# A change to a kernel

A Trainium2 kernel in raw Bass. Each change is traced through the code before it is run; then its result is given, and at the end why.

## The inputs

From the reference program:

~~~python
D_MODEL = 1024
BATCH = 1
SEQ = 512
DEPTH = 2
CHUNK = 64
HEAD_DIM = 64
N_HEADS = (D_MODEL // 2) // HEAD_DIM
N_KV_HEADS = N_HEADS // 4
Q_PER_KV = N_HEADS // N_KV_HEADS
ATTN_WIDTH = N_HEADS * HEAD_DIM
KV_WIDTH = N_KV_HEADS * HEAD_DIM
WINDOW = 128
WINDOW_CHUNKS = WINDOW // CHUNK
POOL_WINDOWS = (2, 4, 8, 16)
POOL_GROUPS = len(POOL_WINDOWS)
POOL_WIDTH = D_MODEL // 2
POOL_GROUP_DIM = POOL_WIDTH // POOL_GROUPS
D_FF = ((8 * D_MODEL // 3 + 255) // 256) * 256
IN_WIDTH = ATTN_WIDTH + 2 * KV_WIDTH + POOL_WIDTH + 2 * D_MODEL
ROPE_THETA = 10000.0
EPS = 1e-6
N_ADA = 9
kernel_name = "hybrid_swa_sink_pool_macaron_adaln"
_drawn_inputs = setup_inputs
def setup_inputs(seed: int = 0) -> dict:
    key = jax.random.key(seed)
    ks = jax.random.split(key, 20)
    f32 = jnp.float32
    def nrm(k, shape, scale):
        return jax.random.normal(k, shape, f32) * scale
    x = nrm(ks[0], (BATCH, SEQ, D_MODEL), 1.0)
    c = nrm(ks[1], (BATCH, D_MODEL), 1.0)
    start = jax.random.randint(ks[2], (BATCH, 1), 0, 64, dtype=jnp.int32) * CHUNK
    positions = start + jnp.arange(SEQ, dtype=jnp.int32)[None, :]
    return {
        "x": x,
        "c": c,
        "positions": positions,
        "w_ada": nrm(ks[3], (DEPTH, D_MODEL, N_ADA * D_MODEL), 0.5 * D_MODEL ** -0.5),
        "b_ada": nrm(ks[4], (DEPTH, N_ADA * D_MODEL), 0.02),
        "norm_g": 1.0 + nrm(ks[5], (DEPTH, 3, D_MODEL), 0.05),
        "w_ff1_up": nrm(ks[6], (DEPTH, D_MODEL, 2 * D_FF), D_MODEL ** -0.5),
        "w_ff1_down": nrm(ks[7], (DEPTH, D_FF, D_MODEL), D_FF ** -0.5),
        "w_in": nrm(ks[8], (DEPTH, D_MODEL, IN_WIDTH), D_MODEL ** -0.5),
        "q_norm_g": 1.0 + nrm(ks[9], (DEPTH, HEAD_DIM), 0.05),
        "k_norm_g": 1.0 + nrm(ks[10], (DEPTH, HEAD_DIM), 0.05),
        "sinks": nrm(ks[11], (DEPTH, N_HEADS), 0.5),
        "w_pool_grp": nrm(ks[12], (DEPTH, POOL_GROUPS, POOL_GROUP_DIM, POOL_GROUP_DIM), POOL_GROUP_DIM ** -0.5),
        "pool_scale": 1.0 + nrm(ks[13], (DEPTH, POOL_WIDTH), 0.1),
        "w_attn_o": nrm(ks[14], (DEPTH, ATTN_WIDTH, D_MODEL), ATTN_WIDTH ** -0.5),
        "w_pool_o": nrm(ks[15], (DEPTH, POOL_WIDTH, D_MODEL), POOL_WIDTH ** -0.5),
        "w_out": nrm(ks[16], (DEPTH, D_MODEL, D_MODEL), D_MODEL ** -0.5),
        "w_ff2_up": nrm(ks[17], (DEPTH, D_MODEL, 2 * D_FF), D_MODEL ** -0.5),
        "w_ff2_down": nrm(ks[18], (DEPTH, D_FF, D_MODEL), D_FF ** -0.5),
    }
def setup_inputs(seed=0):
    import zlib
    import numpy as np
    out = dict(_drawn_inputs(seed))
    spreads = {}
    factors = {'norm_g': 2.914, 'q_norm_g': 8.0, 'k_norm_g': 8.0, 'sinks': 8.0}
    for name, (base, spread) in spreads.items():
        noise = np.random.default_rng([zlib.crc32(name.encode()), seed]).standard_normal(out[name].shape)
        drawn = base * np.exp(spread * noise) if base else spread * noise
        out[name] = __import__('jax').numpy.asarray(drawn.astype(out[name].dtype))
    for name, factor in factors.items():
        out[name] = (out[name] * factor).astype(out[name].dtype)
    return out
~~~

## The kernel

This version passes the check below. Parts that the changes do not touch are left out, as marked.

~~~python
from contextlib import ExitStack
import numpy as np
import concourse.bass as bass
from concourse import mybir
F32 = mybir.dt.float32
F32R = mybir.dt.float32r
I32 = mybir.dt.int32
ALU = mybir.AluOpType
ACT = mybir.ActivationFunctionType
AX_X = mybir.AxisListType.X
P = 128
D = 1024
S = 512
DEPTH = 2
CHUNK = 64
N_CHUNKS = S // CHUNK
HEAD = 64
N_HEADS = 8
N_KV = 2
QPK = N_HEADS // N_KV
POOL_WINDOWS = (2, 4, 8, 16)
PAD = max(POOL_WINDOWS)
D_FF = 2816
N_ADA = 9
EPS = 1e-6
ROPE_THETA = 10000.0
KT = D // P
JT = S // P
HALF_FT = D_FF // P // 2
# ... lines 30 to 35 left out
STAGE_SLOTS, BANKS = 3, 5
STAGE_W = HALF_FT * 2 * P
HI_W = HALF_FT * P
AHEAD = 3
# ... lines 40 to 45 stand in the diff
T_GA = T_P + len(POOL_WINDOWS)
T_GP = T_GA + KT
T_Y = T_GP + KT
T_OUT = T_Y + 2 * KT
MIX_TILES = T_OUT + KT
MIX_LOADS = ([(t, 2) for t in range(0, T_GA, 2)]
# ... lines 52 to 58 left out
LOADED = 128
V_ORDER = (2, 3, 4, 5, 6, 7, 8, 0, 1)
C_ADA, C_NORM, C_POOL, C_QG, C_KG = 0, N_ADA * KT, N_ADA * KT + 3 * KT, N_ADA * KT + 3 * KT + 4, N_ADA * KT + 3 * KT + 5
N_ROWS = C_KG + 1
ADA_SLOTS = 3
# ... lines 64 to 68 left out
SQ = 32
ADA_SUMS = D // SQ
# ... lines 71 to 73 left out
FH = S // 2
HX = KT + 2
XS_SLOTS = 8
SUM_K, SPREAD_K, SUM_B_K, SPREAD_B_K = 4, 4, 1, 5
U_STEPS = 2 * KT
# ... lines 79 to 81 left out
SOFT = 7 * N_CHUNKS
def soft_a(a):
    return 7 * a + 4
# ... lines 85 to 93 stand in the diff
ROUND = 12582912.0
SIN_MAX = 3.1415925
def shape_constants():
    k = np.zeros((P, K_W), np.float32)
# ... lines 98 to 103 stand in the diff
    for g, w in enumerate(POOL_WINDOWS):
        k[:, K_CNT + g * PAD:K_CNT + (g + 1) * PAD] = 1.0 / np.minimum(np.arange(PAD) + 1, w)
    return k
def trunk(nc, x, c, positions, w_ada, b_ada, norm_g, w_ff1_up, w_ff1_down, w_in, q_norm_g, k_norm_g,
          sinks, w_pool_grp, pool_scale, w_attn_o, w_pool_o, w_out, w_ff2_up, w_ff2_down, consts, out):
    ctx = ExitStack()
    with ctx:
        place = [nc.sbuf_base + (-nc.sbuf_base) % 64]
        def region(nbytes):
            at = place[0]
            place[0] += nbytes + (-nbytes) % 32
            return at
        def at(name, shape, dt, offset):
            return nc.alloc_sbuf_tensor_at(name, shape, dt, offset=offset)
# ... lines 118 to 126 left out
        r_misc = region(7 * KB2)
        stage = [at(f"stage{s}", [P, STAGE_W], F32, r_stage + s * STAGE_W * 4) for s in range(STAGE_SLOTS)]
        w_lo = [at(f"w_lo{s}", [P, STAGE_W], F32R, r_stage + s * STAGE_W * 4) for s in range(STAGE_SLOTS)]
        w_hi = [at(f"w_hi{s}", [P, HI_W], F32R, r_hi + s * HI_W * 4) for s in range(BANKS)]
        x_t = at("x_t", [P, KT, S], F32, r_x)
        u_hi = at("u_hi", [P, KT, S], F32R, r_u)
        u_lo = at("u_lo", [P, KT, S], F32R, r_u + KT * KB2)
# ... lines 134 to 141 left out
        ada_block = [at(f"ada_block{i}", [P, KT, BLOCK_W], F32, block_at[i]) for i in range(2 * BLOCKS)]
# ... lines 143 to 147 left out
        silu = at("silu", [P, 2, S], F32, r_g)
        prod = at("prod", [P, 2, S], F32, r_g + 2 * KB2)
        xs = at("xs", [P, XS_SLOTS, FH], F32, r_g + 4 * KB2)
# ... lines 151 to 174 left out
        block_rows = [at(f"block_rows{i}", [P, P], F32, r + 4 * KB2 + i * P * 4) for i in range(2)]
        consts_s = at("consts_s", [P, K_W], F32, region(K_W * 4))
        ones = at("ones", [P, 1], F32, region(32))
        rows = at("rows", [P, DEPTH, P], F32, r_g)
        c_rows = at("c_rows", [KT, P], F32, r_g + DEPTH * P * 4)
# ... lines 180 to 185 stand in the diff
        sink_all = at("sink_all", [P, DEPTH, 4], F32, region(DEPTH * 16))
        neg_sink = at("neg_sink", [P, 4], F32, region(32))
        c_act = at("c_act", [P, KT], F32, region(KT * 4))
        ada_sum = at("ada_sum", [P, N_ADA * KT], F32, region(N_ADA * KT * 4))
        shift_b = at("shift_b", [P, 3, 2, KT], F32, region(6 * KT * 4))
        gate_v = at("gate_v", [P, KT], F32, region(KT * 4))
        scale = at("scale", [P, 3, KT], F32, region(3 * KT * 4))
# ... lines 193 to 205 left out
        ident = consts_s[:, K_ID:K_ID + P]
# ... lines 207 to 211 left out
        bank = [ctx.enter_context(nc.psum_tensor(f"bank{i}", [P, S], F32)) for i in range(BANKS)]
        ps5, ps6, ps7 = [ctx.enter_context(nc.psum_tensor(f"ps{i}", [P, S], F32)) for i in (5, 6, 7)]
# ... lines 214 to 227 stand in the diff
        hi_ready = sem("hi_ready")
        lo_ready = sem("lo_ready")
        tile_done = sem("tile_done")
        product_ready = sem("product_ready")
# ... lines 232 to 240 left out
        xs_ready = sem("xs_ready")
        u_hi_ready = sem("u_hi_ready")
        u_lo_ready = sem("u_lo_ready")
# ... lines 244 to 262 left out
        pads_zeroed = sem("pads_zeroed")
# ... lines 264 to 281 left out
        c_turned = sem("c_turned")
        x_kept = sem("x_kept")
        x_kept_act = sem("x_kept_act")
        x_squared = sem("x_squared")
# ... lines 286 to 291 stand in the diff
        act_step = sem("act_step")
        rows_turned = sem("rows_turned")
        stored = sem("stored")
        def tiles_before(l, i, half=0):
            return l * TILES + (0, 2 * FF_TILES, 2 * FF_TILES + MIX_TILES)[i] + half * FF_TILES
        def loads_before(l, i, half=0):
            per = (0, 2 * FF_LOADS, 2 * FF_LOADS + len(MIX_LOADS))
            return l * (LOADS // STAGE_SLOTS) + per[i] // STAGE_SLOTS + half * (FF_LOADS // STAGE_SLOTS)
        def x_before(l, i, half=0):
# ... lines 301 to 305 left out
        def pieces_before(l, i, half=0):
# ... lines 307 to 311 left out
        def turns_before(l, i, half=0):
            return 5 * l + (0, 3, 3)[i] + 2 * half
        def ff_pieces(l, i, half):
            if i == 0:
                return FF_ADA
            return (FF_ADA if l < DEPTH - 1 else KT) * (1 - half)
        def groups_before(l, i, half=0):
            return l * ADA_GROUPS + (0, 2 * FF_GROUPS, 2 * FF_GROUPS)[i] + half * FF_GROUPS
        CALLS = 7
# ... lines 321 to 324 left out
        DONE = BANKS + 1
# ... lines 326 to 328 left out
        def depth(kind, n):
            if kind == "ff":
# ... lines 331 to 336 stand in the diff
                    i += len(MIX_LOADS)
                else:
                    i, j = ff_load_of(n)
            else:
                i, j = MIX_LOAD_OF[n]
            return i % STAGE_SLOTS, i // STAGE_SLOTS + 1, j
        def stage_tile(t, kind, n):
            s, _, j = slot_of(kind, n)
            k = depth(kind, n)
# ... lines 346 to 351 stand in the diff
            return l * VEC_STEPS + 2 * i - 1
# ... lines 353 to 355 left out
        def _(sp):
            def ff_half(l, i, half, up, down):
# ... lines 358 to 360 left out
                for n in range(FF_LOADS):
                    s = n % STAGE_SLOTS
# ... lines 363 to 369 stand in the diff
                        up_load(up_v, l, half, n)
                    else:
# ... lines 372 to 378 stand in the diff
                assert sent == ff_pieces(l, i, half)
            def up_load(up_v, l, half, n):
                s = n % STAGE_SLOTS
                dst = stage[s][:, :].rearrange("p (k c) -> p k c", c=2 * P)
                at = (half * HALF_FT + n) * P
# ... lines 384 to 394 stand in the diff
                free = pieces_before(l, i, half) + a + 1 - ADA_SLOTS
# ... lines 396 to 402 stand in the diff
            def mix(l):
# ... lines 404 to 407 left out
                for n, (t, k) in enumerate(MIX_LOADS):
# ... lines 409 to 441 left out
                    else:
                        sp.dma_start(dst[:, :, :], out_v[l, :, :, (t - T_OUT) * P:(t - T_OUT + 2) * P]
                                     ).then_inc(loaded[s], LOADED)
                    if n == 0:
                        sp.dma_start(pool_w[:, :, :], w_pool_grp.rearrange("l g i o -> l i g o")[l]
                                     ).then_inc(pool_w_in, 16)
# ... lines 448 to 459 stand in the diff
                    ff_half(l, 0, half, w_ff1_up, w_ff1_down)
# ... lines 461 to 470 left out
        def _(pool):
            def low_part(kind, base, n):
                pool.wait_ge(hi_ready, base + n + 1)
                t = stage_tile(stage, kind, n)
                nc.gpsimd.tensor_tensor(stage_tile(w_lo, kind, n), t, hi_tile(n, depth(kind, n)),
                                        ALU.subtract).then_inc(lo_ready, 1)
            def window_sums(l, g):
# ... lines 478 to 481 left out
                for i in range(g + 1):
                    step = 1 << i
                    done = l * 10 + g * (g + 1) // 2 + i
                    if i:
                        pool.wait_ge(pool_step, done)
                    nc.gpsimd.tensor_tensor(pool_s[i % 2][:, PAD:], src[:, PAD:], src[:, PAD - step:PAD + S - step],
# ... lines 488 to 493 stand in the diff
                    for n in range(0 if l or half else START_TILES - AHEAD, FF_TILES):
                        low_part("ff", tiles_before(l, 0, half), n + AHEAD)
# ... lines 496 to 506 left out
                        low_part("ff", tiles_before(l, 2, half), n + AHEAD)
        @block.scalar
        def _(act):
# ... lines 510 to 528 left out
            def round_u(l, i):
                for q in range(U_STEPS):
# ... lines 531 to 533 left out
                    act.wait_ge(xs_ready, (l * 3 + i) * U_STEPS + q + 1)
                    nc.scalar.activation(u_hi[:, k, h * FH:(h + 1) * FH], xs[:, q % XS_SLOTS, :], ACT.Identity,
                                         bias=shift_b[:, i, 0, k:k + 1]).then_inc(u_hi_ready, 1)
# ... lines 537 to 542 stand in the diff
                        j = n // 2
# ... lines 544 to 550 stand in the diff
                    if l + i + half == 0 and n == 15:
                        act.wait_ge(setup_step, DEPTH + 8)
                        nc.scalar.activation(sin_t[:, :], angle[:, :], ACT.Sin).then_inc(act_step, 1)
# ... lines 554 to 577 left out
            def mix(l):
                tiles, loads = tiles_before(l, 1), loads_before(l, 1)
                for n in range(MIX_TILES):
# ... lines 581 to 617 left out
                    if n >= T_OUT:
# ... lines 619 to 667 stand in the diff
                for half in range(2):
# ... lines 669 to 680 left out
        def _(dve):
            def rsqrt_step(count, src, columns, over, step):
# ... lines 683 to 696 left out
                else:
# ... lines 698 to 704 stand in the diff
                count = vec_before(l, i)
# ... lines 706 to 829 left out
            def ff_half(l, i, half):
                tiles = tiles_before(l, i, half)
                count = products_before(l, i, half)
                for n in range(FF_TILES):
                    if n < 2 * HALF_FT and n % 2 == 1:
                        j = n // 2
                        dve.wait_ge(silu_ready, count + j + 1)
# ... lines 837 to 844 stand in the diff
                        nc.vector.tensor_tensor(h_lo[:, j, :], prod[:, j % 2, :], h_hi[:, j, :], ALU.subtract
# ... lines 846 to 1026 left out
            def angle_step(step):
# ... lines 1028 to 1037 left out
                elif step < 7:
                    ins = nc.vector.scalar_tensor_tensor(angle[:, :], turns[:, :], -(TWO_PI_1, TWO_PI_2, TWO_PI_3)[step - 4],
                                                         angle[:, :], ALU.mult, ALU.add)
# ... lines 1041 to 1074 stand in the diff
                nc.vector.tensor_copy(x_t[:, 4 * h:4 * h + 4, j * P:(j + 1) * P],
                                      bank[g % 4][:, :].rearrange("p (m f) -> p m f", f=P)).then_inc(x_kept, 1)
# ... lines 1077 to 1079 left out
            for l in range(DEPTH):
                dve.wait_ge(rows_turned, l + 1)
# ... lines 1082 to 1093 stand in the diff
                                        ).then_inc(setup_step, 1)
                nc.vector.tensor_tensor(cos_t[:, :], cos_t[:, :], cos_t[:, :], ALU.mult).then_inc(setup_step, 1)
                dve.wait_ge(setup_step, DEPTH + 10)
# ... lines 1097 to 1118 left out
                nc.vector.tensor_copy(out_rows[:, j, h * D // 2:(h + 1) * D // 2], out_bank(t)[:, :]
                                      ).then_inc(turned_kept, 1)
# ... lines 1121 to 1137 stand in the diff
            def u_parts():
                return lambda k: u_hi[:, k, :], lambda k: u_lo[:, k, :]
            def close_tiles(kind, l, i, rhs_hi, rhs_lo, x_count, between=None):
                n_tiles, e = (FF_TILES if kind == "ff" else MIX_TILES), event(l, i) + 1
# ... lines 1142 to 1180 left out
            def first_tiles(l, i, kind):
# ... lines 1182 to 1185 left out
                for h in range(2):
                    frames = slice(h * FH, (h + 1) * FH)
                    for k in range(KT):
# ... lines 1189 to 1195 left out
                        for n in range(FIRST):
                            last = mm(bank[n][:, frames], hi_tile(n, KT)[:, k, :], u_lo[:, k, frames], start=False,
                                      stop=(k == KT - 1))
                            if h and k == KT - 1:
                                last.then_inc(tile_done, 1)
                        if h == 0 and k == SUM_B_K:
# ... lines 1202 to 1207 stand in the diff
                x_count = x_before(l, i, half)
                def one(n):
                    if n < BANKS:
                        if l or i or half:
                            pe.wait_ge(x_updated, x_count + n - (BANKS - 1 if half == 0 else KT - 4))
                    elif n - BANKS < 2 * HALF_FT:
# ... lines 1214 to 1220 stand in the diff
                             before=(lambda k: pe.wait_ge(h_lo_ready, count + k + 1)) if n == 2 * HALF_FT else None)
# ... lines 1222 to 1334 left out
            def turn_x(j):
                pe.wait_ge(x_in[j], 16)
                for h in range(2):
                    g = 2 * j + h
                    if g >= 4:
                        pe.wait_ge(x_kept, g - 3)
                    for m in range(4):
# ... lines 1342 to 1394 stand in the diff
            for j in range(JT):
                turn_x(j)
            pe.wait_ge(consts_in, N_CONSTS)
            pe.wait_ge(pads_zeroed, 1)
# ... lines 1399 to 1417 stand in the diff
                close_tiles("ff", l, i, *h_parts(), x_before(l, i, 1), between)
# ... lines 1419 to 1431 left out
                    first_tiles(l, 0, "ff")
# ... lines 1433 to 1436 left out
                first_tiles(l, 2, "ff")
# ... lines 1438 to 1453 left out
~~~

## The check

Each version is built for the chip and then run in the instruction-level simulator with its race detector on. The run must end, and the outputs must be finite and agree with the reference within bounds. A version can fail by a data race, a semaphore race, a deadlock, NaN or inf, wrong values, a read of memory that it has not written, or a refusal by the build. The simulator fills memory that was never written with NaN and refuses most reads of bytes that still belong to an earlier tile.

## Change 1, to the kernel above

~~~diff
--- before.py
+++ after.py
@@ -40,6 +40,9 @@
 BLOCKS = 4
 BLOCK_W = D // BLOCKS
 START_TILES = 4
+UNITS = 5
+PLAIN = 4
+FIRST_ORDER = (0, 2, 1, 3)
 FF_TILES = 2 * HALF_FT + KT
 FF_LOADS = FF_TILES // 2
 T_K, T_V, T_P = 4, 5, 6
@@ -85,9 +88,10 @@
 HALF = HEAD // 2
 HEADS_W, HEADS_AT = 40, 8
 K_ID, K_HEADS, K_FREQ, K_SIGN, K_CNT = 0, P, P + HEADS_W, P + HEADS_W + 1, P + HEADS_W + 2
+K_PAIR = K_CNT + 4 * max(POOL_WINDOWS)
 def sum_row(t):
     return 8 if t == T_K else 4 * (t % 2) + t // 2
-K_W = K_CNT + len(POOL_WINDOWS) * PAD
+K_W = K_PAIR + 2
 TWO_PI_1 = 6.28125
 TWO_PI_2 = float(np.float32(np.round((2 * np.pi - TWO_PI_1) * 2.0**20) / 2.0**20))
 TWO_PI_3 = float(np.float32(2 * np.pi - TWO_PI_1 - TWO_PI_2))
@@ -98,6 +102,8 @@
     row = np.arange(P)
     k[row, K_ID + row] = 1.0
     k[row, K_HEADS + HEADS_AT + 2 * (row // HALF % N_KV)] = 1.0
+    for h in range(2):
+        k[[2 * h * SQ, (2 * h + 1) * SQ], K_PAIR + h] = 1.0
     inv = (ROPE_THETA ** (-np.arange(0, HEAD, 2, dtype=np.float64) / HEAD)).astype(np.float32)
     k[:, K_FREQ] = inv[row % (HEAD // 2)]
     k[:, K_SIGN] = np.where(row < HEAD, 1.0, -1.0)
@@ -180,6 +186,8 @@
         pos_i = at("pos_i", [P, S], I32, r_g + 4 * KB2)
         angle = at("angle", [P, S], F32, r_g + 5 * KB2)
         turns = at("turns", [P, S], F32, r_g + 6 * KB2)
+        x_wide = at("x_wide", [P, KT - PLAIN, S], F32, r_misc)
+        bias_t = at("bias_t", [P, START_TILES], F32, region(START_TILES * 4))
         x_ss = at("x_ss", [P, JT], F32, region(32))
         vec = at("vec", [P, DEPTH, N_ROWS], F32, region(DEPTH * N_ROWS * 4))
         lay = at("lay", [P, N_ROWS], F32, region(N_ROWS * 4))
@@ -214,14 +222,23 @@
         def out_bank(t):
             return (ps5, ps6, ps7, bank[2], bank[0], bank[1])[t % OUT_BANKS]
         def x_full(k):
-            return xs[:, 2 * (k % 4):2 * (k % 4) + 2, :].rearrange("p a f -> p (a f)")
+            if k >= PLAIN:
+                return x_wide[:, k - PLAIN, :]
+            return xs[:, 2 * k:2 * k + 2, :].rearrange("p a f -> p (a f)")
         def sem(name):
             return ctx.enter_context(nc.semaphore(name))
         c_in = sem("c_in")
         consts_in = sem("consts_in")
         late_in = sem("late_in")
         x_in = [sem(f"x_in{j}") for j in range(JT)]
-        block_in = [sem(f"block_in{i}") for i in range(BLOCKS)]
+        unit_in = [sem(f"unit_in{i}") for i in range(UNITS)]
+        plain_hi = sem("plain_hi")
+        plain_lo = sem("plain_lo")
+        plain_used = sem("plain_used")
+        bias_kept = sem("bias_kept")
+        bias_summed = sem("bias_summed")
+        bias_turned = sem("bias_turned")
+        bias_ready = sem("bias_ready")
         loaded = [sem(f"loaded{s}") for s in range(STAGE_SLOTS)]
         ada_in = [sem(f"ada_in{i}") for i in range(ADA_SLOTS)]
         pool_w_in = sem("pool_w_in")
@@ -286,6 +303,7 @@
         block_done = sem("block_done")
         block_kept = sem("block_kept")
         block_turned = sem("block_turned")
+        table_ready = sem("table_ready")
         first_vec = sem("first_vec")
         sink_ready = sem("sink_ready")
         setup_step = sem("setup_step")
@@ -331,6 +349,8 @@
                 return KT if n < 2 * HALF_FT or n >= FF_TILES else HALF_FT
             return QPK if T_Y <= n < T_OUT else KT
         def slot_of(kind, n):
+            if kind == "first":
+                return n % 2, 1, n // 2
             if kind == "ff" or n >= MIX_TILES:
                 if kind == "mix":
                     i, j = ff_load_of(n - MIX_TILES)
@@ -346,6 +366,12 @@
             return t[s][:, 0:k * 2 * P].rearrange("p (k c) -> p k c", c=2 * P)[:, :, j * P:(j + 1) * P]
         def hi_tile(n, k):
             return w_hi[n % BANKS][:, 0:k * P].rearrange("p (k c) -> p k c", c=P)
+        def unit_blocks(u):
+            if u < 2:
+                return [(1, u)]
+            return [(0, u), (1, u)] if u < BLOCKS else [(0, 0), (0, 1)]
+        def unit_at(u):
+            return u if u < 2 else 2 * u - 2
         N_CONSTS = 16 * 9
         READS = 1 + 2 * KT
         def vec_before(l, i):
@@ -363,7 +389,10 @@
                     dst = stage[s][:, :].rearrange("p (k c) -> p k c", c=2 * P)
                     early = l + i + half == 0 and n < STAGE_SLOTS
                     if not early:
-                        sp.wait_ge(tile_done, tiles_before(l, i, half) + 2 * n - 5 + DONE)
+                        last = 2 * n - 5 + (l + i + half == 0 and n == STAGE_SLOTS)
+                        sp.wait_ge(tile_done, tiles_before(l, i, half) + last + DONE)
+                        if l + i + half == 0 and n == STAGE_SLOTS:
+                            sp.wait_ge(bias_summed, 1)
                     if early:
                         pass
                     elif n < HALF_FT:
@@ -372,7 +401,8 @@
                         m = 2 * (n - HALF_FT)
                         sp.dma_start(dst[:, :, :], down_v[l, :, half * HALF_FT:(half + 1) * HALF_FT, m * P:(m + 2) * P]
                                      ).then_inc(loaded[s], LOADED)
-                    while (sent < ff_pieces(l, i, half) and 2 * n >= (sent + ADA_SLOTS if sent >= ADA_SLOTS else 0)
+                    late = 2 * (l + i + half == 0)
+                    while (sent < ff_pieces(l, i, half) and 2 * n >= (sent + ADA_SLOTS + late if sent >= ADA_SLOTS else 0)
                            and (n >= STAGE_SLOTS - 1 or l + i + half)):
                         ada_piece(l, i, half, sent)
                         sent += 1
@@ -384,11 +414,15 @@
                 for j in range(2):
                     sp.dma_start(dst[:, 0:KT, j * P:(j + 1) * P], up_v[l, :, :, at + j * D_FF:at + P + j * D_FF]
                                  ).then_inc(loaded[s], LOADED // 2)
-            def ada_block_load(b):
+            def unit_load(u):
                 src = w_ada.rearrange("l (k p) n -> l p k n", p=P)
-                for v in range(2):
-                    sp.dma_start(ada_block[2 * b + v][:, :, :], src[0, :, :, v * D + b * BLOCK_W:v * D + (b + 1) * BLOCK_W]
-                                 ).then_inc(block_in[b], 16)
+                for i, (v, b) in enumerate(unit_blocks(u)):
+                    sp.dma_start(ada_block[unit_at(u) + i][:, :, :],
+                                 src[0, :, :, v * D + b * BLOCK_W:v * D + (b + 1) * BLOCK_W]).then_inc(unit_in[u], 16)
+            def first_load(j):
+                up_v = w_ff1_up.rearrange("l (k p) n -> l p k n", p=P)
+                dst = stage[j][:, 0:KT * 2 * P].rearrange("p (k c) -> p k c", c=2 * P)
+                sp.dma_start(dst[:, :, :], up_v[0, :, :, j * D_FF:j * D_FF + 2 * P]).then_inc(loaded[j], LOADED)
             def ada_piece(l, i, half, a):
                 g, k = divmod(a, KT)
                 src = w_ada.rearrange("l (k p) n -> l k p n", p=P)
@@ -396,7 +430,7 @@
                 if free > 0:
                     sp.wait_ge(ada_used, free)
                 else:
-                    sp.wait_ge(block_done, BLOCKS)
+                    sp.wait_ge(block_done, UNITS)
                 v = 2 + half * FF_GROUPS + g if i == 0 else (N_ADA - 1 + g) % N_ADA
                 sp.dma_start(ada_stage[a % ADA_SLOTS][:, :], src[l + (i > 0 and g > 0), k, :, v * D:(v + 1) * D]
                              ).then_inc(ada_in[a % ADA_SLOTS], 16)
@@ -448,12 +482,13 @@
             for j in range(JT):
                 sp.dma_start(x_rows[:, j, :], x[0, j * P:(j + 1) * P, :]).then_inc(x_in[j], 16)
             first_up = w_ff1_up.rearrange("l (k p) n -> l p k n", p=P)
-            ada_block_load(0)
-            up_load(first_up, 0, 0, 0)
-            up_load(first_up, 0, 0, 1)
-            ada_block_load(1)
-            ada_block_load(2)
-            ada_block_load(3)
+            unit_load(0)
+            unit_load(1)
+            first_load(0)
+            first_load(1)
+            unit_load(2)
+            unit_load(3)
+            unit_load(4)
             up_load(first_up, 0, 0, 2)
             for l in range(DEPTH):
                 for half in range(2):
@@ -488,6 +523,19 @@
                                             ALU.add).then_inc(pool_step, 1)
                     src = pool_s[i % 2]
             nc.gpsimd.memset(ones[:, :], 1.0).then_inc(pads_zeroed, 1)
+            b_rows = b_ada.rearrange("l (r c) -> r l c", c=P)
+            cut = (N_ADA - 2) * KT
+            pool.dma_start(rows[C_ADA:C_ADA + cut, :, :], b_rows[2 * KT:]).then_inc(consts_in, 16)
+            pool.dma_start(rows[C_ADA + cut:C_NORM, :, :], b_rows[0:2 * KT]).then_inc(consts_in, 16)
+            for i in range(DEPTH):
+                pool.dma_start(rows[C_NORM:C_POOL, i, :], norm_g[i].rearrange("n (r c) -> (n r) c", c=P)
+                              ).then_inc(consts_in, 16)
+            pool.dma_start(rows[C_POOL:C_QG, :, :], pool_scale.rearrange("l (r c) -> r l c", c=P)).then_inc(consts_in, 16)
+            for row, src in ((C_QG, q_norm_g), (C_KG, k_norm_g)):
+                for i in range(DEPTH):
+                    twice = src[i:i + 1, :].rearrange("o (h c) -> o h c", h=2).unsqueeze(2).to_broadcast([1, 2, N_KV, HALF])
+                    pool.dma_start(rows[row:row + 1, i, :].rearrange("p (h g c) -> p h g c", h=2, g=N_KV), twice
+                                  ).then_inc(consts_in, 16)
             pool.wait_ge(lo_ready, START_TILES)
             for l in range(DEPTH):
                 for half in range(2):
@@ -537,6 +585,8 @@
             def ff_half(l, i, half):
                 tiles, loads = tiles_before(l, i, half), loads_before(l, i, half)
                 for n in range(FF_TILES):
+                    if tiles + n + AHEAD == START_TILES + 1:
+                        act.wait_ge(bias_summed, 1)
                     if START_TILES < tiles + n + AHEAD < DEPTH * TILES:
                         round_weights("ff", tiles, loads, n + AHEAD)
                     if n < 2 * HALF_FT and n % 2 == 0:
@@ -544,7 +594,11 @@
                         act.wait_ge(tile_done, tiles + n + DONE)
                         if j >= 2:
                             act.wait_ge(product_ready, products_before(l, i, half) + j - 1)
-                        nc.scalar.activation(silu[:, j % 2, :], bank[n % BANKS][:, :], ACT.Silu
+                        bias = 0.0
+                        if l + i + half == 0 and n < START_TILES:
+                            act.wait_ge(bias_ready, 1)
+                            bias = bias_t[:, n:n + 1]
+                        nc.scalar.activation(silu[:, j % 2, :], bank[n % BANKS][:, :], ACT.Silu, bias=bias
                                              ).then_inc(silu_ready, 1)
                     if l + i + half == 0 and n == 2:
                         positions_load()
@@ -619,49 +673,52 @@
                         square_tile(event(l, 1) + 1, n - T_OUT)
             act.dma_start(consts_s[:, :], consts).then_inc(c_in, 16)
             act.dma_start(c_rows[:, :], c.rearrange("b (r c) -> (b r) c", c=P)).then_inc(c_in, 16)
-            b_rows = b_ada.rearrange("l (r c) -> r l c", c=P)
-            cut = (N_ADA - 2) * KT
-            act.dma_start(rows[C_ADA:C_ADA + cut, :, :], b_rows[2 * KT:]).then_inc(consts_in, 16)
-            act.dma_start(rows[C_ADA + cut:C_NORM, :, :], b_rows[0:2 * KT]).then_inc(consts_in, 16)
-            for i in range(DEPTH):
-                act.dma_start(rows[C_NORM:C_POOL, i, :], norm_g[i].rearrange("n (r c) -> (n r) c", c=P)
-                              ).then_inc(consts_in, 16)
-            act.dma_start(rows[C_POOL:C_QG, :, :], pool_scale.rearrange("l (r c) -> r l c", c=P)).then_inc(consts_in, 16)
-            for row, src in ((C_QG, q_norm_g), (C_KG, k_norm_g)):
-                for i in range(DEPTH):
-                    twice = src[i:i + 1, :].rearrange("o (h c) -> o h c", h=2).unsqueeze(2).to_broadcast([1, 2, N_KV, HALF])
-                    act.dma_start(rows[row:row + 1, i, :].rearrange("p (h g c) -> p h g c", h=2, g=N_KV), twice
-                                  ).then_inc(consts_in, 16)
-            act.wait_ge(c_turned, 1)
-            nc.scalar.activation(c_act[:, :], ps5[:, 0:KT], ACT.Silu).then_inc(act_step, 1)
+            act.wait_ge(pads_zeroed, 1)
+            nc.scalar.activation(x_ss[:, 0:1], ones[:, :], ACT.Silu).then_inc(table_ready, 1)
             for j in range(JT):
                 act.wait_ge(x_in[j], 16)
+                if j == 0:
+                    act.wait_ge(table_ready, 1)
                 if j >= 2:
                     act.wait_ge(x_squared, j - 1)
                 nc.scalar.activation(x_sq[j % 2][:, :], x_rows[:, j, :], ACT.Square, accum_out=x_ss[:, j:j + 1]
                                      ).then_inc(x_squared, 1)
+                if j == 1:
+                    act.wait_ge(c_turned, 1)
+                    nc.scalar.activation(c_act[:, :], ps5[:, 0:KT], ACT.Silu).then_inc(act_step, 1)
             for j in (2, 3):
                 act.wait_ge(turned, 2 * j + 2)
                 nc.scalar.activation(x_t[:, 4:KT, j * P:(j + 1) * P],
                                      bank[(2 * j + 1) % 4][:, :].rearrange("p (m f) -> p m f", f=P), ACT.Copy
                                      ).then_inc(x_kept_act, 1)
             def first_weights(n):
-                s, count, _ = slot_of("ff", n)
+                kind = "first" if n < START_TILES else "ff"
+                s, count, _ = slot_of(kind, n)
                 act.wait_ge(loaded[s], LOADED * count)
-                nc.scalar.activation(hi_tile(n, KT), stage_tile(stage, "ff", n), ACT.Copy).then_inc(hi_ready, 1)
-            for b in range(BLOCKS):
-                if b == 0:
-                    first_weights(0)
-                    first_weights(1)
-                for k in (2 * b, 2 * b + 1):
-                    act.wait_ge(xs_ready, 2 * k + 2)
-                    nc.scalar.activation(u_hi[:, k, :], x_full(k)[:, :], ACT.Identity, bias=shift_b[:, 0, 0, k:k + 1]
-                                         ).then_inc(u_hi_ready, 2)
-                if b == 0:
-                    first_weights(2)
-                    first_weights(3)
-                if b == 2:
-                    first_weights(START_TILES)
+                nc.scalar.activation(hi_tile(n, KT), stage_tile(stage, kind, n), ACT.Copy).then_inc(hi_ready, 1)
+            def plain_u(k):
+                act.wait_ge(xs_ready, 2 * k + 2)
+                nc.scalar.activation(u_hi[:, k, :], x_full(k)[:, :], ACT.Copy).then_inc(plain_hi, 1)
+            def first_u(k):
+                act.wait_ge(xs_ready, 2 * k + 2)
+                if k < PLAIN:
+                    act.wait_ge(first_vec, 9)
+                    act.wait_ge(plain_used, 1)
+                nc.scalar.activation(u_hi[:, k, :], x_full(k)[:, :], ACT.Identity, bias=shift_b[:, 0, 0, k:k + 1]
+                                     ).then_inc(u_hi_ready, 2)
+            plain_u(0)
+            plain_u(1)
+            first_weights(0)
+            first_weights(2)
+            plain_u(2)
+            plain_u(3)
+            first_weights(1)
+            first_weights(3)
+            for k in range(PLAIN, KT):
+                first_u(k)
+            first_weights(START_TILES)
+            for k in range(PLAIN):
+                first_u(k)
             for l in range(DEPTH):
                 if l:
                     round_u(l, 0)
@@ -698,7 +755,7 @@
                     ins = nc.vector.scalar_tensor_tensor(y, t, 1.5, y, ALU.add, ALU.mult)
                 ins.then_inc(newton, 1)
             def low_part(kind, base, n):
-                dve.wait_ge(hi_ready, base + n + 1)
+                dve.wait_ge(hi_ready, base + (FIRST_ORDER[n] if kind == "first" else n) + 1)
                 nc.vector.tensor_tensor(stage_tile(w_lo, kind, n), stage_tile(stage, kind, n),
                                         hi_tile(n, depth(kind, n)), ALU.subtract).then_inc(lo_ready, 1)
             def vectors(l, i):
@@ -837,8 +894,14 @@
                         dve.wait_ge(tile_done, tiles + n + DONE)
                         if j:
                             dve.wait_ge(h_lo_ready, count + j)
-                        nc.vector.tensor_tensor(prod[:, j % 2, :], silu[:, j % 2, :], bank[n % BANKS][:, :], ALU.mult
-                                                ).then_inc(product_ready, 1)
+                        if l + i + half == 0 and n < START_TILES:
+                            if j == 0:
+                                dve.wait_ge(bias_ready, 1)
+                            ins = nc.vector.scalar_tensor_tensor(prod[:, j % 2, :], bank[n % BANKS][:, :], bias_t[:, n:n + 1],
+                                                                 silu[:, j % 2, :], ALU.add, ALU.mult)
+                        else:
+                            ins = nc.vector.tensor_tensor(prod[:, j % 2, :], silu[:, j % 2, :], bank[n % BANKS][:, :], ALU.mult)
+                        ins.then_inc(product_ready, 1)
                         dve.wait_ge(product_ready, count + j + 1)
                         nc.vector.tensor_copy(h_hi[:, j, :], prod[:, j % 2, :]).then_inc(h_hi_ready, 1)
                         dve.wait_ge(h_hi_ready, count + j + 1)
@@ -1041,34 +1104,45 @@
                 else:
                     ins = nc.vector.tensor_scalar(angle[:, :], angle[:, :], SIN_MAX, -SIN_MAX, ALU.min, ALU.max)
                 ins.then_inc(setup_step, 1)
-            def block_vectors(b):
-                k = slice(2 * b, 2 * b + 2)
-                src = (ps7, bank[4])[b % 2][:, 0:P]
-                dve.wait_ge(block_done, b + 1)
-                nc.vector.tensor_copy(block_rows[b % 2][:, :], src).then_inc(block_kept, 1)
-                dve.wait_ge(block_turned, b + 1)
+            def unit_vectors(u):
+                src = (ps7, bank[4])[u % 2][:, 0:P]
+                dve.wait_ge(block_done, u + 1)
+                nc.vector.tensor_copy(block_rows[u % 2][:, :], src).then_inc(block_kept, 1)
+                dve.wait_ge(block_turned, u + 1)
                 at = (N_ADA - 2) * KT
                 bias = lay[:, C_ADA + at:C_ADA + at + 2 * KT].rearrange("p (v k) -> p v k", k=KT)
-                summed = ps5[:, 0:P].rearrange("p (v k r) -> p v k r", v=2, r=32)[:, :, :, 0]
-                nc.vector.tensor_tensor(shift_b[:, 0, :, k], summed, bias[:, :, k], ALU.add).then_inc(first_vec, 1)
-                dve.wait_ge(first_vec, 2 * b + 1)
-                nc.vector.scalar_tensor_tensor(scale[:, 0, k], shift_b[:, 0, 1, k], 1.0, lay[:, C_NORM + 2 * b:C_NORM + 2 * b + 2],
+                if u == BLOCKS:
+                    summed = ps5[:, 0:P].rearrange("p (k r) -> p k r", r=SQ)[:, :, 0]
+                    nc.vector.tensor_tensor(shift_b[:, 0, 0, 0:PLAIN], summed, bias[:, 0, 0:PLAIN], ALU.add).then_inc(first_vec, 1)
+                    return
+                k = slice(2 * u, 2 * u + 2)
+                if u < 2:
+                    nc.vector.tensor_tensor(shift_b[:, 0, 1, k], ps5[:, 0:2], bias[:, 1, k], ALU.add).then_inc(first_vec, 1)
+                else:
+                    summed = ps5[:, 0:P].rearrange("p (v k r) -> p v k r", v=2, r=SQ)[:, :, :, 0]
+                    nc.vector.tensor_tensor(shift_b[:, 0, :, k], summed, bias[:, :, k], ALU.add).then_inc(first_vec, 1)
+                dve.wait_ge(first_vec, 2 * u + 1)
+                nc.vector.scalar_tensor_tensor(scale[:, 0, k], shift_b[:, 0, 1, k], 1.0, lay[:, C_NORM + 2 * u:C_NORM + 2 * u + 2],
                                                ALU.add, ALU.mult).then_inc(first_vec, 1)
-            def block_u(b):
-                dve.wait_ge(first_vec, 2 * b + 2)
-                for k in (2 * b, 2 * b + 1):
+            def unit_xs(u):
+                dve.wait_ge(first_vec, 2 * u + 2)
+                for k in (2 * u, 2 * u + 1):
                     if k == 0:
                         dve.wait_ge(rstd_spread, 2)
                     if k == 4:
                         dve.wait_ge(x_kept_act, 2)
-                    if k >= 4:
-                        dve.wait_ge(u_lo_ready, 2 * (k - 4) + 2)
                     nc.vector.scalar_tensor_tensor(x_full(k)[:, :], x_t[:, k, :], scale[:, 0, k:k + 1], ps6[:, :],
                                                    ALU.mult, ALU.mult).then_inc(xs_ready, 2)
-                for k in (2 * b, 2 * b + 1):
-                    dve.wait_ge(u_hi_ready, 2 * k + 2)
-                    nc.vector.scalar_tensor_tensor(u_lo[:, k, :], x_full(k)[:, :], shift_b[:, 0, 0, k:k + 1], u_hi[:, k, :],
-                                                   ALU.add, ALU.subtract).then_inc(u_lo_ready, 2)
+            def plain_low(k):
+                dve.wait_ge(plain_hi, k + 1)
+                nc.vector.tensor_tensor(u_lo[:, k, :], x_full(k)[:, :], u_hi[:, k, :], ALU.subtract).then_inc(plain_lo, 1)
+            def first_low(k):
+                dve.wait_ge(u_hi_ready, 2 * ((k - PLAIN) % KT) + 2)
+                nc.vector.scalar_tensor_tensor(u_lo[:, k, :], x_full(k)[:, :], shift_b[:, 0, 0, k:k + 1], u_hi[:, k, :],
+                                               ALU.add, ALU.subtract).then_inc(u_lo_ready, 2)
+            def bias_column():
+                dve.wait_ge(bias_turned, 1)
+                nc.vector.tensor_copy(bias_t[:, :], ps5[:, 0:P].rearrange("p (n r) -> p n r", r=SQ)[:, :, 0]).then_inc(bias_ready, 1)
             for g in (0, 1, 2, 3, 4, 6):
                 j, h = divmod(g, 2)
                 dve.wait_ge(turned, g + 1)
@@ -1082,12 +1156,29 @@
                 nc.vector.tensor_copy(vec[:, l, :], (ps6, ps7)[l][:, 0:N_ROWS]).then_inc(setup_step, 1)
             dve.wait_ge(setup_step, DEPTH)
             nc.vector.tensor_copy(lay[:, :], vec[:, 0, :]).then_inc(vec_step, 1)
-            for b in range(BLOCKS):
-                block_vectors(b)
-                block_u(b)
-                if b == 0:
-                    for n in range(START_TILES):
-                        low_part("ff", 0, n)
+            unit_vectors(0)
+            unit_xs(0)
+            unit_vectors(1)
+            plain_low(0)
+            plain_low(1)
+            unit_xs(1)
+            plain_low(2)
+            plain_low(3)
+            for n in FIRST_ORDER:
+                low_part("first", 0, n)
+            for u in (2, 3):
+                unit_vectors(u)
+                unit_xs(u)
+                first_low(2 * u)
+                first_low(2 * u + 1)
+            unit_vectors(4)
+            first_low(0)
+            dve.wait_ge(bias_summed, 1)
+            nc.vector.tensor_copy(block_rows[1][:, :], ps7[:, 0:P]).then_inc(bias_kept, 1)
+            first_low(1)
+            first_low(2)
+            bias_column()
+            first_low(3)
             def angles_done():
                 dve.wait_ge(act_step, 3)
                 nc.vector.tensor_scalar(sin_t[:, :], sin_t[:, :], consts_s[:, K_SIGN:K_SIGN + 1], None, ALU.mult
@@ -1121,17 +1212,18 @@
         @block.tensor
         def _(pe):
             mm = nc.tensor.matmul
-            def tile(kind, base, n, rhs_hi, rhs_lo, before=None, middle=None):
+            def tile(kind, base, n, rhs_hi, rhs_lo, before=None, middle=None, order=None):
                 k_n = depth(kind, n)
                 hi, lo = hi_tile(n, k_n), stage_tile(w_lo, kind, n)
                 pe.wait_ge(hi_ready, base + n + 1)
                 pe.wait_ge(lo_ready, base + n + 1)
-                for k in range(k_n):
+                order = order or range(k_n)
+                for k in order:
                     if before:
                         before(k)
-                    mm(bank[n % BANKS][:, :], hi[:, k, :], rhs_hi(k), start=(k == 0), stop=False)
+                    mm(bank[n % BANKS][:, :], hi[:, k, :], rhs_hi(k), start=(k == order[0]), stop=False)
                     mm(bank[n % BANKS][:, :], hi[:, k, :], rhs_lo(k), start=False, stop=False)
-                    last = mm(bank[n % BANKS][:, :], lo[:, k, :], rhs_hi(k), start=False, stop=(k == k_n - 1))
+                    last = mm(bank[n % BANKS][:, :], lo[:, k, :], rhs_hi(k), start=False, stop=(k == order[-1]))
                     if middle and k == k_n // 2 - 1:
                         middle()
                 last.then_inc(tile_done, 1)
@@ -1202,6 +1294,11 @@
                             norm_sum(event(l, i), 1)
                         if h == 0 and k == SPREAD_B_K:
                             norm_spread(l, i, 1)
+            def shifted(k):
+                if k == 0:
+                    bias_turn()
+                pe.wait_ge(u_hi_ready, 2 * ((k - PLAIN) % KT) + 2)
+                pe.wait_ge(u_lo_ready, 2 * ((k - PLAIN) % KT) + 2)
             def ff_half(l, i, half):
                 base = tiles_before(l, i, half)
                 count = products_before(l, i, half)
@@ -1214,7 +1311,9 @@
                         pe.wait_ge(product_ready, count + (n - BANKS) // 2 + 1)
                     else:
                         pe.wait_ge(x_updated, x_count + n - BANKS - 2 * HALF_FT + 1)
-                    if n < 2 * HALF_FT:
+                    if l + i + half == 0 and n == START_TILES:
+                        tile("ff", base, n, *u_parts(), before=shifted, order=(4, 5, 6, 7, 0, 1, 2, 3))
+                    elif n < 2 * HALF_FT:
                         tile("ff", base, n, *u_parts())
                     else:
                         tile("ff", base, n, *h_parts(),
@@ -1342,53 +1441,72 @@
                         last = nc.tensor.transpose(bank[g % 4][:, m * P:(m + 1) * P],
                                                    x_rows[:, j, (4 * h + m) * P:(4 * h + m + 1) * P], ident)
                     last.then_inc(turned, 1)
-            def block_sums(b):
-                pe.wait_ge(block_in[b], 32)
-                if b >= 2:
-                    pe.wait_ge(block_kept, b - 1)
-                dst = (ps7, bank[4])[b % 2]
-                for k in range(KT):
+            def unit_sums(u):
+                pe.wait_ge(unit_in[u], 16 * len(unit_blocks(u)))
+                if u >= 2:
+                    pe.wait_ge(block_kept, u - 1)
+                dst = (ps7, bank[4])[u % 2]
+                steps = KT // 2 if u < 2 else KT
+                for step in range(steps):
                     for j in range(4):
-                        v, half = divmod(j, 2)
+                        a, b = divmod(j, 2)
+                        k, half, src = (2 * step + b, a, ada_block[u]) if u < 2 else (step, b, ada_block[unit_at(u) + a])
                         last = mm(dst[32 * j:32 * j + 32, 0:P], c_act[:, k:k + 1].to_broadcast([P, 32]),
-                                  ada_block[2 * b + v][:, k, half * P:(half + 1) * P], start=(k == 0), stop=(k == KT - 1))
+                                  src[:, k, half * P:(half + 1) * P], start=(step == 0), stop=(step == steps - 1))
                 last.then_inc(block_done, 1)
-            def block_turn(b):
-                pe.wait_ge(block_kept, b + 1)
-                if b:
-                    pe.wait_ge(first_vec, 2 * b - 1)
-                nc.tensor.transpose(ps5[:, 0:P], block_rows[b % 2][:, :], ident).then_inc(block_turned, 1)
-            def block_tiles(b):
-                if b == 0:
-                    for n0 in range(0, START_TILES, 2):
-                        for k in range(2):
-                            for part, ready in ((u_hi, u_hi_ready), (u_lo, u_lo_ready)):
-                                if n0 == 0:
-                                    pe.wait_ge(ready, 2 * k + 2)
-                                for n in (n0, n0 + 1):
-                                    if k == 0 and part is u_hi:
-                                        pe.wait_ge(hi_ready, n + 1)
-                                    mm(bank[n][:, :], hi_tile(n, KT)[:, k, :], part[:, k, :], start=(k == 0 and part is u_hi),
-                                       stop=False)
-                        for n in (n0, n0 + 1):
-                            pe.wait_ge(lo_ready, n + 1)
-                            for k in range(2):
-                                mm(bank[n][:, :], stage_tile(w_lo, "ff", n)[:, k, :], u_hi[:, k, :], start=False, stop=False)
-                    return
+            def unit_turn(u):
+                pe.wait_ge(block_kept, u + 1)
+                if u:
+                    pe.wait_ge(first_vec, 2 * u - 1)
+                if u < 2:
+                    last = mm(ps5[:, 0:2], block_rows[u % 2][:, :], consts_s[:, K_PAIR:K_PAIR + 2], start=True, stop=True)
+                else:
+                    last = nc.tensor.transpose(ps5[:, 0:P], block_rows[u % 2][:, :], ident)
+                last.then_inc(block_turned, 1)
+            def idle_products(count):
+                for _ in range(count):
+                    mm(bank[3][:, 0:P], ident, ident, start=True, stop=True)
+            def plain_products(tiles, ks):
+                for k in ks:
+                    for part, ready in ((u_hi, plain_hi), (u_lo, plain_lo)):
+                        pe.wait_ge(ready, k + 1)
+                        for n in tiles:
+                            if k == 0 and part is u_hi:
+                                pe.wait_ge(hi_ready, FIRST_ORDER[n] + 1)
+                            mm(bank[n][:, :], hi_tile(n, KT)[:, k, :], part[:, k, :], start=(k == 0 and part is u_hi), stop=False)
+            def plain_low_products(n):
+                pe.wait_ge(lo_ready, FIRST_ORDER[n] + 1)
+                for k in range(PLAIN):
+                    last = mm(bank[n][:, :], stage_tile(w_lo, "first", n)[:, k, :], u_hi[:, k, :], start=False, stop=False)
+                return last
+            def late_products(b, after):
+                done = 0
                 for k in (2 * b, 2 * b + 1):
-                    pe.wait_ge(u_hi_ready, 2 * k + 2)
+                    pe.wait_ge(u_hi_ready, 2 * (k - PLAIN) + 2)
                     for n in range(START_TILES):
                         mm(bank[n][:, :], hi_tile(n, KT)[:, k, :], u_hi[:, k, :], start=False, stop=False)
-                        mm(bank[n][:, :], stage_tile(w_lo, "ff", n)[:, k, :], u_hi[:, k, :], start=False, stop=False)
-                    if k % 2 and b + 1 < BLOCKS:
-                        block_turn(b + 1)
-                    pe.wait_ge(u_lo_ready, 2 * k + 2)
+                        mm(bank[n][:, :], stage_tile(w_lo, "first", n)[:, k, :], u_hi[:, k, :], start=False, stop=False)
+                        done += 2
+                        if done in after:
+                            after[done]()
+                    pe.wait_ge(u_lo_ready, 2 * (k - PLAIN) + 2)
                     for n in range(START_TILES):
                         last = mm(bank[n][:, :], hi_tile(n, KT)[:, k, :], u_lo[:, k, :], start=False, stop=(k == KT - 1))
                         if k == KT - 1:
                             last.then_inc(tile_done, 1)
-                    if k % 2 == 0 and b + 1 < BLOCKS:
-                        block_sums(b + 1)
+            def shift_bias():
+                pe.wait_ge(first_vec, 9)
+                pe.wait_ge(block_kept, UNITS)
+                for k in range(PLAIN):
+                    for part in range(2):
+                        for n in range(START_TILES):
+                            w = hi_tile(n, KT).bitcast(F32) if part == 0 else stage_tile(w_lo, "first", n).bitcast(F32)
+                            last = mm(ps7[32 * n:32 * n + 32, 0:P], shift_b[:, 0, 0, k:k + 1].to_broadcast([P, 32]), w[:, k, :],
+                                      start=(k + part == 0), stop=(k == PLAIN - 1 and part == 1))
+                last.then_inc(bias_summed, 1)
+            def bias_turn():
+                pe.wait_ge(bias_kept, 1)
+                nc.tensor.transpose(ps5[:, 0:P], block_rows[1][:, :], ident).then_inc(bias_turned, 1)
             pe.sem_inc(tile_done, BANKS)
             pe.wait_ge(c_in, 32)
             nc.tensor.transpose(ps5[:, 0:KT], c_rows[:, :], ident[0:KT, 0:KT]).then_inc(c_turned, 1)
@@ -1399,19 +1517,33 @@
             for l in range(DEPTH):
                 nc.tensor.transpose((ps6, ps7)[l][:, 0:N_ROWS], rows[0:N_ROWS, l, :], ident[0:N_ROWS, 0:N_ROWS]
                                     ).then_inc(rows_turned, 1)
+            pe.wait_ge(x_kept, 6)
+            pe.wait_ge(x_kept_act, 2)
+            idle_products(4)
             pe.wait_ge(act_step, 1)
             pe.wait_ge(setup_step, DEPTH)
             pe.wait_ge(newton, newton_before(2))
             for j in range(JT):
                 last = mm(ps6[:, j * P:(j + 1) * P], nw_y[:, j:j + 1].to_broadcast([P, P]), ident, start=True, stop=True)
             last.then_inc(rstd_spread, 2)
-            block_sums(0)
-            block_turn(0)
-            block_tiles(0)
-            block_sums(1)
-            block_turn(1)
-            for b in range(1, BLOCKS):
-                block_tiles(b)
+            unit_sums(0)
+            unit_turn(0)
+            unit_sums(1)
+            unit_turn(1)
+            idle_products(6)
+            plain_products((0,), (0, 1))
+            plain_products((2,), (0, 1))
+            plain_products((0, 2), (2, 3))
+            plain_products((1, 3), range(PLAIN))
+            for n in FIRST_ORDER:
+                last = plain_low_products(n)
+                if n == 1:
+                    unit_sums(2)
+            last.then_inc(plain_used, 1)
+            unit_turn(2)
+            late_products(2, {6: lambda: unit_sums(3), 8: lambda: unit_turn(3)})
+            late_products(3, {6: lambda: unit_sums(4), 8: lambda: unit_turn(4)})
+            shift_bias()
             def ff(l, i, between=None):
                 for half in range(2):
                     ff_half(l, i, half)
~~~

### Trace

1. Hunks in order.
- Constants UNITS, PLAIN, FIRST_ORDER; two new constant columns at K_PAIR.
- x_wide (4 x 512 fp32, 8 KiB in r_misc) and bias_t are added. x_full uses xs for k<4 and x_wide for k>=4.
- Semaphores: unit_in replaces block_in; plain_*, bias_* and table_ready are new.
- slot_of gains "first"; unit_blocks and unit_at are added.
- SP: the wait for load 3, `late`, unit loads, first_load, and a wait for UNITS.
- Pool now issues the nine constant DMAs.
- ACT: a bias_summed wait, Silu with a bias, a dummy Silu, a new start order.
- DVE: new start order, biased product, bias column.
- PE: unit sums, idle products, plain products, shift_bias, bias_turn, and tile 4 in order 4..7, 0..3.

2. Weight layout. `first_load(j)` brings columns j*D_FF to j*D_FF+256 into stage[j], so stage[0] holds gates 0 and 1 and stage[1] holds ups 0 and 1. `return n % 2, 1, n // 2` gives tile 2 as slot 0, j=1 (gate 1) and tile 3 as slot 1, j=1 (up 1). One increment of 128 meets LOADED*1. For "first", depth falls to `QPK if T_Y <= n < T_OUT else KT`, which is 8.

3. Order counts. ACT rounds 0, 2, 1, 3, and DVE's low_part follows that order waiting for 1, 2, 3, 4. PE waits `FIRST_ORDER[n] + 1`: tile 0 for 1, tile 2 for 2, tile 1 for 3, tile 3 for 4. FIRST_ORDER is its own inverse, so every wait names the right tile.

4. Unit sums. Are the quadrants mapped properly? For u=0, j=(a,b) takes k=2*step+b and half a, in four steps. Rows 0 and 32 are the partial sums of half 0, rows 64 and 96 those of half 1. K_PAIR has ones on exactly those rows, so `ps5[:, 0:2]` holds the two scale columns. For u=2 and 3, a is v, matching "(v k r)". For u=4, a is the block, so column 2a+b is shift k=0..3. unit_at gives 0, 1, 2, 4, 6, covering eight blocks. Each quadrant opens its own group, which the Trainium skill's PSUM page allows (zero regions are per bank x quadrant).

5. PSUM reuse in the sums. ps7 serves units 0, 2, 4; bank[4] serves 1 and 3. unit_sums(u) waits block_kept u-1: unit 2 waits 1, unit 4 waits 3. For ps5, unit_turn(u) waits first_vec 2u-1, the increment of DVE's add that reads ps5. Unit 4 waits 7, which is unit 3's add. block_rows[u%2] is rewritten only after DVE has waited for block_turned u. PE waits setup_step DEPTH before unit_sums(0) overwrites ps7.

6. idle_products write bank[3]. Group 3 is read by DVE and group 7 by ACT. `x_kept, 6` and `x_kept_act, 2` cover all eight groups. The second burst comes before tile 3's first start matmul on PE, with no reader between.

7. Plain products. u_hi[0..3] and u_lo[0..3] are written twice; can the second write overtake a reader? plain_used comes from the last low product of tile 3, after all plain products. `act.wait_ge(plain_used, 1)` holds first_u(0..3); DVE's first_low waits on that u_hi_ready. DVE's plain reads of u_hi precede PE's plain_lo 4 wait. No overtaking remains.

8. Late products. first_u runs 4..7 then 0..3, so k's count is 2*((k-4)%8)+2: k=4 gives 2, k=7 gives 8, k=0 gives 10, k=3 gives 16. PE's `2 * (k - PLAIN) + 2` agrees for 4..7. `done` reaches 6 and 8 once, within the first k. unit_turn(4) waits block_kept 5; DVE gets there after first_low(7), which needs only ACT's first_u(7) and xs_ready 16. No cycle appears.

9. Bias matmuls. shift_bias waits first_vec 9 (2+2+2+2+1) and block_kept 5, so shift_b is written and ps7 free. Both operands are F32, the weights through bitcast. Tile n owns quadrant n of ps7. DVE copies to block_rows[1], last turned for unit 3 and already awaited. The transpose puts tile n's sum in column 32n, which "(n r)" picks. The plain part omits the shift for k<4, and the bias adds it back through hi and lo weights; k>=4 carries it in u. The value is complete.

10. Weight lifetime. Could slot 0 or w_hi[0] be refilled under shift_bias? Load 3 waits last=2*3-5+1=2, tile_done 8, meaning tiles 0, 1 and 2 are finished, plus bias_summed. Load 4 waits tile 3 and follows on SP. ACT's tile 5 rounding (n=2) waits bias_summed. Both refills are held.

11. Deadlock round the bias. ACT at n=0 waits bias_ready; it needs bias_turn inside tile 4 at k=0. Tile 4 needs hi_ready 5, issued by `first_weights(START_TILES)` before, and lo_ready 5 from Pool, which starts at four. bias_kept needs first_low(0), which needs first_u(0), which needs first_vec 9; unit_turn(4) came earlier. After bias_turn, k=3 needs u_lo_ready 16; first_low(3) follows bias_column and has its input. The chain ends.

12. ps5 after bias_turn: may PE reuse it before bias_column reads? PE passes u_lo_ready 16 in tile 4, incremented by first_low(3), behind bias_column on DVE, whose queue the Trainium skill gives as strict FIFO. Tile 4's accumulation is in bank[4], untouched by the turn; unit 3's copy there was counted in block_kept.

13. xs overlaps pos_i, angle and turns. ACT reaches positions_load only after bias_ready, behind first_low(0) and (1) on DVE; its own waits are left out. turns is written by DVE itself, only after its own wait for bias_ready, whose increment comes behind first_low(2).

14. x_wide in r_misc: neighbours are partly left out. Printed, block_rows begins at r + 4*KB2, and x_wide is 4*KB2 long, so they meet without overlap if r is r_misc. x_sq and block_at positions are not shown.

15. ada pieces. With `late`=2, piece a, from piece 3 on, goes out when 2n >= a+5. FF_ADA is left out; the v formula suggests 24 pieces. Piece 23 needs 28, and FF_LOADS=15 gives n=14, 2n=28, so the assert holds exactly. The consumers' tile positions are left out, so a cycle there cannot be excluded by print. The first three wait for UNITS sums.

16. New operands. The biased product has one PSUM tensor (bank), a [P,1] SBUF scalar and SBUF silu; legal. The dummy Silu reads ones after pads_zeroed and writes x_ss column 0; the first Square waits table_ready. The nine Pool DMAs (2+2+1+4) meet 144 on consts_in. xs_ready and u counters still end at 16.

17. Weighing. No printed line yields a fault. The riskiest access is shift_bias's read of stage and w_hi memory that the next loads refill, closed by `sp.wait_ge(bias_summed, 1)` and ACT's like wait. Residual doubt lies in the hidden r_misc layout and the piece consumers. The forecast is a pass.

Verdict before the run: it passes the check (chance of passing: 80 in 100).

### Result

The version passed the check. It also gave the right result on a Trainium2 chip.

## Why change 1 passed

A near version failed with a data race:

~~~text
RaceCondition: Single-core race (core 0)
WRITE(stage0_49) without proper synchronization with prior op READ(w_lo0_52) which is PE instruction #283, but this WRITE is only synchronized with PE instructions through #277. The current op is SDMA packets on HWDGE queue of SP (qSPDynamicHW) engines 0,1,2,3,4,5,6,7,8,9,10,11,12,13,14,15 (#19 on engine 0).
Prior Instruction I-7001 :  PE Matmult out=[dt.float32@ps7_set:[[512, 32], [1, 128]]] in=[dt.float32@w_lo0_52_set:[[2816, 128], [1, 128]], dt.float32@shift_b_138_set:[[48, 128], [0, 32]]] start_tensor_calc=False stop_tensor_calc=False tile_size=(128, 32) tile_position=(0, 0) 
[cut]
~~~

From that version to this one:

~~~diff
--- before.py
+++ after.py
@@ -392,4 +392,6 @@
                         last = 2 * n - 5 + (l + i + half == 0 and n == STAGE_SLOTS)
                         sp.wait_ge(tile_done, tiles_before(l, i, half) + last + DONE)
+                        if l + i + half == 0 and n == STAGE_SLOTS:
+                            sp.wait_ge(bias_summed, 1)
                     if early:
                         pass
@@ -584,4 +586,6 @@
                 tiles, loads = tiles_before(l, i, half), loads_before(l, i, half)
                 for n in range(FF_TILES):
+                    if tiles + n + AHEAD == START_TILES + 1:
+                        act.wait_ge(bias_summed, 1)
                     if START_TILES < tiles + n + AHEAD < DEPTH * TILES:
                         round_weights("ff", tiles, loads, n + AHEAD)
~~~

The easiest break is the lifetime of the first weights. `shift_bias` reads `hi_tile(n, KT)` and `stage_tile(w_lo, "first", n)` for tiles 0 to 3 after those tiles have incremented `tile_done`, so that semaphore no longer says their memory is free. Load 3 goes into stage slot 0, the same bytes as `w_lo0`. Its wait is 2*3-5+1+6 = 8; five come from `pe.sem_inc(tile_done, BANKS)`, so 8 covers only tiles 0, 1 and 2.

`sp.wait_ge(bias_summed, 1)` closes this, because `bias_summed` is incremented by the last matmul of `shift_bias`.

The near version lacked that wait. Its message names the SP queue's write of `stage0_49` against PE #283, a matmul into `ps7` from `w_lo0_52` and `shift_b`, with the write synchronized only through #277. The printed loops give the same distance: tile 2's last product, then tile 3's, then four high-part products, then the first low-part one with tile 0, six later, with `start=False`.

The rule is in the code and the message: a DMA that refills a buffer must be ordered after the last matmul that reads it. The chip also gave the right result for this version.

The trace in hindsight. Step 10 decided it: it recounted `tile_done 8` as tiles 0, 1 and 2 and named `bias_summed` as what holds load 3. The near version's message confirms that pair.



Steps 13, 14 and 15 rested partly on left-out lines: the positions load, the layout of `r_misc`, and the consumers of the ada pieces, with 24 pieces inferred from the `v` formula. The pass settles those doubts for the simulator's check, and the chip run gave right values.

To carry over. When a change adds a late reader of staged weights after the semaphore that frees their slots, recount each refill's wait and check that it covers the new reader's last instruction.
